# A change to a kernel

A Trainium2 kernel in raw Bass. Each change is traced through the code before it is run; then its result is given, and at the end why.

## The inputs

From the reference program:

~~~python
D_MODEL = 1024
BATCH = 1
SEQ = 512
DEPTH = 2
GRID_W = 64
CTX_LEN = 256
EPS = 1e-6
A_HEADS = 4
A_QK_DIM = 64
A_V_DIM = 2 * A_QK_DIM
B_HEADS = 8
B_HEAD_DIM = 64
A_Q_W = A_HEADS * 2 * A_QK_DIM
A_V_W = A_HEADS * A_V_DIM
B_W = B_HEADS * B_HEAD_DIM
ATTN_SPLITS = [A_Q_W, 2 * A_Q_W, 2 * A_Q_W + A_V_W, 2 * A_Q_W + A_V_W + B_W, 2 * A_Q_W + A_V_W + 2 * B_W]
ATTN_IN_W = 2 * A_Q_W + A_V_W + 3 * B_W
ATTN_OUT_W = A_V_W + B_W
Q_BLOCK = 128
NA_ROWS = 8
NA_COLS = 16
ROPE_BASE = 10000.0
CHUNK = 128
C_GROUPS = 8
C_WIDTH = D_MODEL
C_GROUP_W = C_WIDTH // C_GROUPS
PEER_HEADS = 8
N_KEYS = 128
N_EXPERTS = N_KEYS * N_KEYS
PEER_KEY_DIM = 256
PEER_HALF = PEER_KEY_DIM // 2
PEER_TOPK = 16
PEER_BLOCK = 128
N_ATTN_LAYERS = (DEPTH + 1) // 2
N_CHUNK_LAYERS = DEPTH // 2
kernel_name = "hybrid_diffattn_natten_chunkgmlp_peer_prefix"
_drawn_inputs = setup_inputs
def setup_inputs(seed: int = 0) -> dict:
    key = jax.random.key(seed)
    ks = jax.random.split(key, 26)
    D = D_MODEL
    La, Lc = N_ATTN_LAYERS, N_CHUNK_LAYERS
    def nrm(k, shape, s):
        return jax.random.normal(k, shape, jnp.float32) * s
    return {
        "x": nrm(ks[0], (BATCH, SEQ, D), 1.0),
        "c": nrm(ks[1], (BATCH, D), 1.0),
        "ctx": nrm(ks[2], (BATCH, CTX_LEN, D), 1.0),
        "c_ctx": nrm(ks[3], (D,), 1.0),
        "w_mod": nrm(ks[4], (DEPTH, D, 6 * D), D ** -0.5),
        "b_mod": nrm(ks[5], (DEPTH, 6 * D), 0.02),
        "attn_w_in": nrm(ks[6], (La, D, ATTN_IN_W), D ** -0.5),
        "attn_w_out": nrm(ks[7], (La, ATTN_OUT_W, D), ATTN_OUT_W ** -0.5),
        "lambda_q1": nrm(ks[8], (La, A_QK_DIM), 0.1),
        "lambda_k1": nrm(ks[9], (La, A_QK_DIM), 0.1),
        "lambda_q2": nrm(ks[10], (La, A_QK_DIM), 0.1),
        "lambda_k2": nrm(ks[11], (La, A_QK_DIM), 0.1),
        "subln_g": 1.0 + nrm(ks[12], (La, A_V_DIM), 0.05),
        "na_rpb": nrm(ks[13], (La, B_HEADS, 2 * NA_ROWS - 1, 2 * NA_COLS - 1), 0.5),
        "chunk_w_in": nrm(ks[14], (Lc, D, 2 * C_WIDTH), D ** -0.5),
        "chunk_b_in": nrm(ks[15], (Lc, 2 * C_WIDTH), 0.02),
        "chunk_ln_g": 1.0 + nrm(ks[16], (Lc, C_WIDTH), 0.05),
        "chunk_ln_b": nrm(ks[17], (Lc, C_WIDTH), 0.02),
        "chunk_w_s": nrm(ks[18], (Lc, C_GROUPS, CHUNK, CHUNK), CHUNK ** -0.5),
        "chunk_b_s": 1.0 + nrm(ks[19], (Lc, C_GROUPS, CHUNK), 0.05),
        "chunk_w_out": nrm(ks[20], (Lc, C_WIDTH, D), C_WIDTH ** -0.5),
        "peer_w_query": nrm(ks[21], (DEPTH, D, PEER_HEADS * PEER_KEY_DIM), D ** -0.5),
        "peer_sub_keys": nrm(ks[22], (DEPTH, PEER_HEADS, 2, N_KEYS, PEER_HALF), PEER_HALF ** -0.5),
        "peer_u": nrm(ks[23], (DEPTH, N_EXPERTS, D), D ** -0.5),
        "peer_v": nrm(ks[24], (DEPTH, N_EXPERTS, D), PEER_HEADS ** -0.5),
        "final_norm_g": 1.0 + nrm(ks[25], (D,), 0.05),
    }
def setup_inputs(seed=0):
    import zlib
    import numpy as np
    out = dict(_drawn_inputs(seed))
    spreads = {}
    factors = {'lambda_k1': 5.891, 'lambda_q2': 6.397, 'chunk_b_in': 3.39, 'chunk_ln_b': 4.607}
    for name, (base, spread) in spreads.items():
        noise = np.random.default_rng([zlib.crc32(name.encode()), seed]).standard_normal(out[name].shape)
        drawn = base * np.exp(spread * noise) if base else spread * noise
        out[name] = jnp.asarray(drawn.astype(out[name].dtype))
    for name, factor in factors.items():
        out[name] = (out[name] * factor).astype(out[name].dtype)
    return out
~~~

## The kernel

This version passes the check below. Parts that the changes do not touch are left out, as marked.

~~~python
import math
from contextlib import ExitStack
import numpy as np
import concourse.bass as bass
from concourse import mybir
F32 = mybir.dt.float32
F32R = mybir.dt.float32r
BF16 = mybir.dt.bfloat16
F16 = mybir.dt.float16
U32 = mybir.dt.uint32
ACT = mybir.ActivationFunctionType
ALU = mybir.AluOpType
AX = mybir.AxisListType.X
P = 128
D = 1024
KT = D // P
T = 512
TT = T // P
# ... lines 19 to 21 left out
CW = 512
NMOD = 6 * D // CW
GRID_W = 64
NA_ROWS, NA_COLS = 8, 16
# ... lines 26 to 32 left out
DEPTH = 2
# ... lines 34 to 36 left out
PARTS = 4
# ... lines 38 to 72 left out
def backbone(nc, a, out):
    with ExitStack() as ctx:
        def sb(name, kib, shape, dt=F32):
            return nc.alloc_sbuf_tensor_at(name, shape, dt, offset=BASE + int(kib * 1024))
        def sem(name):
            return ctx.enter_context(nc.semaphore(name))
# ... lines 79 to 81 left out
        ident = sb("ident", 17.25, [P, P])
        iota = sb("iota", 17.75, [P, P])
        cond = sb("cond", 18.25, [P, KT, 2])
        condS = sb("condS", 18.375, [P, KT, 2])
        bmod = sb("bmod", 18.5, [P, DEPTH, 6 * KT])
        fing = sb("fing", 19, [P, KT])
        rinv = sb("rinv", 20, [P, T])
        roots = sb("roots", 20, [P, 2, TT])
        warm = sb("warm", 20.0625, [P, 1])
        bu = sb("bu", 22, [P, KT])
        iota8 = sb("iota8", 22.75, [P, NHI])
        carrier = sb("carrier", 22.6875, [P, 1])
        iota16 = sb("iota16", 22.125, [P, TOPK])
        lamv = sb("lamv", 22.25, [P, 8])
        sublg = sb("sublg", 22.5, [P, 1])
        subg8 = sb("subg8", 22.53125, [P, 1])
        ones_row = sb("ones_row", 19.25, [1, P])
        zero_row = sb("zero_row", 19.75, [1, P], BF16)
        lamtmp = sb("lamtmp", 104, [P, 2, DH])
        lamin = sb("lamin", 23, [P, 4, DH])
        xm = sb("xm", 24, [P, KT, T])
        sq8 = [[sb(f"sq{part}_{k}", at, [P, T]) for k, at in enumerate(places)]
               for part, places in enumerate(((40, 42, 44, 46, 48, 50, 52, 54), (108, 110, 112, 114, 84, 86, 80, 82)))]
        ring = [sb(f"ring{n}", 134 + 16 * n, [P, KT, CW]) for n in range(RING + 1)]
        modw = [sb(f"modw{n}", 182 + 4 * n, [P, KT // PARTS, CW]) for n in range(PARTS)]
        macc = sb("macc", 128, [P, 2, CW])
        modall = sb("modall", 56, [P, 2 * D // CW, KT, CW])
        modrow = sb("modrow", 166, [2, 2 * D // CW, CW])
        rinvc = sb("rinvc", 133, [P, TC])
        sq0 = sb("sq0", 198, [P, 2, T])
        xc = sb("xc", 40, [P, KT, TC])
        ctxT = sb("ctxT", 48, [P, KT, TC])
        qaT = sb("qaT", 56, [P, HA, T])
        kaT = sb("kaT", 64, [P, HA, TK])
        qbT = sb("qbT", 76, [P, HB // 2, T])
        kbT = sb("kbT", 84, [P, HB // 2, TK])
        va = sb("va", 96, [P, KK, CW])
        vb = sb("vb", 108, [P, KK, CW])
        cosT = sb("cosT", 120, [P, T])
        sinT = sb("sinT", 122, [P, T])
        xinhi = sb("xinhi", 166, [P, KT, T], F32R)
        xinlo = sb("xinlo", 24, [P, KT, T], F32R)
        xchi = sb("xchi", 48, [P, KT, TC], F32R)
        xclo = sb("xclo", 40, [P, KT, TC], F32R)
        inhi = [sb(f"inhi{n}", at, [P, CW], F32R) for n, at in enumerate((124, 126, 202, 204))]
        rot = sb("rot", 132, [P, P])
        mask = sb("mask", 132.5, [P, GRID_W])
        ropetmp = sb("ropetmp", 198, [P, T])
        oT = sb("oT", 24, [P, KT, T])
        btab = [sb(f"btab{n}", at, [P, 2, 16, GRID_W]) for n, at in enumerate((40, 174))]
        osq = sb("osq", 54, [P, 2, P])
# ... lines 133 to 135 left out
        ATbuf = [sb(f"ATbuf{n}", at, [P, 2 * TK]) for n, at in enumerate((120, 48))]
        Abuf = [sb(f"Abuf{n}", at, [P, 2 * TK]) for n, at in enumerate((126, 194))]
# ... lines 138 to 143 left out
        lng = sb("lng", 40, [P, D])
        lnb = sb("lnb", 44, [P, D])
        bsb = sb("bsb", 48, [P, KT, P])
        wsT = sb("wsT", 52, [P, KT, P])
        bvrow = sb("bvrow", 56, [1, D])
        bvlo = sb("bvlo", 56, [1, D], F32R)
        bvhi = sb("bvhi", 65, [1, D], F32R)
# ... lines 151 to 155 left out
        vsb = sb("vsb", 72, [P, TT, D])
# ... lines 157 to 163 left out
        qhi_first = [[sb(f"qhi{layer}_{n}", at, [P, KT, P], F32R) for n, at in enumerate(places)]
                     for layer, places in enumerate(((112, 116, 96), (112, 116, 104)))]
        qhi_ring = [sb(f"qhi{n}", at, [P, KT, P], F32R) for n, at in enumerate((96, 100, 104, 28, 32, 36))]
        rdiag = sb("rdiag", 108, [P, TT, P])
        vrow = [sb(f"vrow{n}", at, [P, D]) for n, at in enumerate((60, 64, 68, 182))]
        acc = sb("acc", 74, [P, D])
# ... lines 170 to 175 left out
        ring_lo = [sb(f"ring_lo{n}", 134 + 16 * n, [P, KT, CW], F32R) for n in range(RING + 1)]
# ... lines 177 to 182 left out
        mixhi = [[sb(f"mixhi{part}_{n}", at, [P, CW], F32R) for n, at in enumerate(places)]
                 for part, places in enumerate(((72, 74, 104, 106), (120, 122, 124, 126)))]
        keysT = sb("keysT", 198, [P, HP, NKEY])
        S = sb("S", 108, [P, HP, TT, NKEY])
# ... lines 187 to 191 left out
        Ahot = [sb(f"Ahot{n}", at, [P, 2, TOK, P], F16) for n, at in enumerate((148, 156, 180))]
        Bhot = [sb(f"Bhot{n}", at, [P, TOK, P], F16) for n, at in enumerate((154, 162, 184))]
# ... lines 194 to 209 left out
        Vraw = [sb(f"Vraw{n}", at, [P, D]) for n, at in enumerate((108, 112, 84, 196, 200))]
        Vhi = [sb(f"Vhi{n}", at, [P, D], F32R) for n, at in enumerate((116, 120, 88))]
        Vlo = [sb(f"Vlo{n}", at, [P, D], F32R) for n, at in enumerate((124, 128, 92))]
        act = [sb(f"act{n}", at, [P, TD]) for n, at in enumerate((132, 80, 82, 72))]
        Gin = [sb(f"Gin{n}", at, [P, NCHT, NGRP, CHT]) for n, at in enumerate((166, 96))]
# ... lines 215 to 220 left out
        ps = ctx.enter_context(nc.psum_tensor("ps", [P, 8, T], F32))
        def scores_of(u):
            b = 3 * (u % 2)
            return ps[:, b:b + 3, :].rearrange("p b n -> p (b n)").rearrange("p (m k) -> p m k", m=2)
        turned = ps[:, 6, :]
        o_bank = ps[:, 7, 0:P]
        osums = ps[:, 7, P:P + HA * TT]
        NIN, NOUT, NQ, NGI = 6, 2, 4, 4
        chunks = ([("attn_in", 0, c) for c in range(NIN)] + [("attn_out", 0, c) for c in range(NOUT)]
# ... lines 230 to 232 left out
        W_OUT = NIN
# ... lines 234 to 237 left out
        NFIRST = 2 * D // CW
        NCH = DEPTH * NMOD
        slot_of, landed_by, before = [], [], []
        taken = [[] for _ in range(RING + 1)]
        for n, (kind, layer, c) in enumerate(chunks):
# ... lines 243 to 275 left out
        for c, (name, dst) in enumerate((("rope", qaT), ("rope", kaT), ("v", va), ("copy", qbT), ("copy", kbT),
                                         ("v", vb))):
            if name == "v":
                for tt in range(KK):
                    x, xl, at = (xinhi, xinlo, tt) if tt < TT else (xchi, xclo, tt - TT)
                    use = in_bank()
                    bank = ps[:, use % IN_BANKS, :]
                    in_job(c, use, bank, tokens(c, x, xl, at))
                    in_evicted("copy", use, dst[:, tt, :], bank)
                continue
            for f in range(4):
                use = in_bank()
                bank = ps[:, use % IN_BANKS, :]
                in_job(c, use, bank, columns(c, f, xinhi, xinlo))
                in_evicted(name, use, dst[:, f, 0:T], bank)
            if c in (1, 4):
                for pair in range(2):
                    use = in_bank()
                    bank = ps[:, use % IN_BANKS, :]
                    for f in range(2):
                        in_job(c, use, bank[:, f * TC:(f + 1) * TC], columns(c, 2 * pair + f, xchi, xclo), f)
                    in_evicted("copy", use, dst[:, 2 * pair:2 * pair + 2, T:TK],
                               bank.rearrange("p (f t) -> p f t", f=2))
        ropes = [e[3] for e in in_evict if e[0] == "rope"]
        ROPE_AT = {KT + 1 + 4 * r: r for r in range(2 * HA)}
        def in_read(i):
            c, k = i // KT, i % KT
            return (in_used, c * (KT - 1) + k + 1) if k < KT - 1 else (proj_mm, sum(job[0] <= c for job in in_jobs))
        consts_in = sem("consts_in")
        h_in = sem("h_in")
        ctx_in = sem("ctx_in")
        tab_in = sem("tab_in")
        modall_in = [sem(f"modall_in{c}") for c in range(2 * D // CW)]
        w_in = [sem(f"w_in{n}") for n in range(RING + 1)]
        mod_mm = sem("mod_mm")
# ... lines 311 to 316 stand in the diff
        mod_read = sem("mod_read")
        cond_ready = sem("cond_ready")
        mod_ready = sem("mod_ready")
        dve_step = sem("dve_step")
        lam_sum = sem("lam_sum")
        lam_exp = sem("lam_exp")
        lam_ready = sem("lam_ready")
        sq_ready = sem("sq_ready")
        sq_used = sem("sq_used")
        sq_paired = sem("sq_paired")
        sq_summed = sem("sq_summed")
        sq_added = sem("sq_added")
        ms_ready = sem("ms_ready")
        rms_ready = sem("rms_ready")
        rdiag_ready = sem("rdiag_ready")
        rspread_mm = sem("rspread_mm")
        oms_ready = sem("oms_ready")
        spread_ready = sem("spread_ready")
        spread_mm = sem("spread_mm")
        orms_ready = sem("orms_ready")
# ... lines 337 to 340 left out
        x_ready = sem("x_ready")
# ... lines 342 to 393 left out
        xin_split = sem("xin_split")
# ... lines 395 to 405 left out
        up_mm = sem("up_mm")
        H_ready = sem("H_ready")
        dn_mm = sem("dn_mm")
        dn_last = sem("dn_last")
        dn_added = sem("dn_added")
        gl_in = sem("gl_in")
        bias_hi = sem("bias_hi")
        bias_split = sem("bias_split")
        v_mm = sem("v_mm")
        v_gelu = sem("v_gelu")
        v_normed = sem("v_normed")
        u_mm = sem("u_mm")
        u_gelu = sem("u_gelu")
        sv_mm = sem("sv_mm")
        y_ready = sem("y_ready")
        stored = sem("stored")
        NP1 = PARTS * NFIRST
        mslot = [m % PARTS for m in range(PARTS * NCH)]
        mbefore = [m - PARTS if m - PARTS >= NP1 else None for m in range(PARTS * NCH)]
        mlanded = [16 * (m // PARTS - NFIRST + 1) for m in range(PARTS * NCH)]
# ... lines 426 to 432 stand in the diff
                units.append(("diff", h, qt))
        for h in range(HB // 2):
            for qt in range(TT):
                units.append(("near", h, qt))
        NU = len(units)
        HEAD_END = HA * TT
        K_ORDER = [HA, 0, 1, HA + 1, 2, 3, HA + 2, HA + 3]
        SPLIT_AT = {22: 2, 24: 1, 26: 2, 28: 1, 30: 1}
        MEAN_AT, ROOT_AT, INV_AT = HEAD_END + 1, HEAD_END + 2, HEAD_END + 3
        NORM_AT = {20: 0, 22: 1, 24: 2, 26: 3}
        def maps(u):
            return 1 if units[u][0] == "diff" else 2
        def pieces(u):
            return ((0, 4), (4, KK)) if maps(u) == 1 else ((0, 4), (4, 8), (8, 2 * KK))
        def turned_before(u):
            return sum(len(pieces(w)) for w in range(max(u, 0)))
        sh1, sc1, g1, sh2, sc2, g2 = [KT * n for n in range(6)]
        NORMS = [(hT, T, xm, 0, sh1, sc1, 0), (ctxT, TC, xc, 0, sh1, sc1, 1), (hT, T, xm, 0, sh2, sc2, 0),
                 (hT, T, xm, 1, sh1, sc1, 0), (hT, T, xm, 1, sh2, sc2, 0), (hT, T, xm, None, None, None, 0)]
        PAIRS = (0, 2, 4)
# ... lines 453 to 475 left out
        def query_bank(n):
            return ps[:, (2, 3, 1, 0)[n] if n < 4 else 2 + n % 2, :]
# ... lines 478 to 480 left out
        def up_bank(m):
            return ps[:, m % 2, :]
        def hot_bank(half):
            return ps[:, 2 + half % 4, :]
        def down_bank(d):
            return ps[:, (d + 2) % KT, :]
# ... lines 487 to 506 left out
        def _(sp):
# ... lines 508 to 510 left out
            sp.dma_start(ident[:, :], a["ident"]).then_inc(consts_in, 16)
            def load_chunk(n):
# ... lines 513 to 515 left out
                sp.dma_start(slots[n][:, :, :],
                             a[kind][layer].rearrange("(k p) n -> p k n", p=P)[:, :, c * CW:(c + 1) * CW]
                             ).then_inc(w_in[slot_of[n]], 16)
            sp.dma_start(hT[:, :, :], a["xT"].rearrange("(k p) t -> p k t", p=P)).then_inc(h_in, 16)
            def load_first(c):
                sp.dma_start(modall[:, c, :, :],
                             a["w_mod"][0].rearrange("(k p) n -> p k n", p=P)[:, :, c * CW:(c + 1) * CW]
# ... lines 523 to 529 left out
            def load_mod_part(m):
                if mbefore[m] is not None:
                    sp.wait_ge(mod_read, mbefore[m] - NP1 + 1)
                layer, c, part = m // (PARTS * NMOD), m // PARTS % NMOD, m % PARTS
                rows = KT // PARTS
                sp.dma_start(modw[mslot[m]][:, :, :],
                             a["w_mod"][layer].rearrange("(k p) n -> p k n", p=P)[
                                 :, part * rows:(part + 1) * rows, c * CW:(c + 1) * CW]
# ... lines 538 to 545 left out
            events = [(KT * (c - 1), 1, c) for c in range(2, NIN)]
            events += [(PART_AT[mbefore[m]], 0, m) for m in range(SOON, PARTS * NCH)]
# ... lines 548 to 654 left out
        def _(act_e):
            act_e.wait_ge(consts_in, 64)
            nc.scalar.activation(condS[:, :, :], cond[:, :, :], ACT.Silu).then_inc(cond_ready, 1)
            def norm(n, while_added=None, while_summed=None, while_spread=None):
                stats(n, while_added, while_summed)
                if while_spread is not None:
                    while_spread()
                if NORMS[n][4] is not None:
                    shift(n)
            def stats(n, while_added=None, while_summed=None):
                src, width, dst, layer, sh, sc, who = NORMS[n]
                if n >= 2:
                    nc.scalar.activation(warm[:, :], ones[:, 0:1], ACT.Sqrt)
                for k in range(KT):
                    if k == 2 and while_added is not None:
                        while_added()
                    if n >= 2:
                        added, count = ((h_added, n_mixer[0]), (dn_added, n_peer[0]),
                                        (h_added, n_mixer[1]), (dn_added, n_peer[1]))[n - 2]
                        act_e.wait_ge(added, count - KT + k + 1)
                    nc.scalar.activation(squares(n, k), src[:, k, :], ACT.Square).then_inc(sq_ready, 1)
                if while_summed is not None:
                    while_summed()
                act_e.wait_ge(ms_ready, n + 1)
                if n >= 2:
# ... lines 680 to 688 stand in the diff
                                         bias=mods[:, layer, sh + k, who:who + 1]).then_inc(x_ready, 1)
            def split_mix(i0, i1):
                for i in range(i0, i1):
                    n = MIX[i // KT][0]
                    if i % KT == 0:
                        act_e.wait_ge(w_in[slot_of[n]], landed_by[n])
                    if i >= 4:
                        act_e.wait_ge(*mix_read(i - 4))
# ... lines 697 to 703 stand in the diff
            act_e.wait_ge(ctx_in, 16)
            stats(1, None, lambda: row_to_sbuf(1))
            row_to_sbuf(2)
            def split_in(i):
                n = W_IN + i // KT
                if i % KT == 0:
                    act_e.wait_ge(w_in[slot_of[n]], landed_by[n])
                if i >= 4:
                    act_e.wait_ge(*in_read(i - 4))
# ... lines 713 to 721 stand in the diff
                        if c == i // KT:
                            act_e.wait_ge(proj_mm, done)
                            nc.scalar.copy(dst, bank).then_inc(rope_raw if kind == "rope" else proj_out, 1)
                if i + 4 < NIN * KT:
                    split_in(i + 4)
                if i == 1:
                    shift(1)
            act_e.wait_ge(lam_sum, 1)
            nc.scalar.activation(lamv[:, 2:4], lamv[:, 0:2], ACT.Exp).then_inc(lam_exp, 1)
            def exps(u, m):
                j = 2 * u + m
                if m == 0:
                    act_e.wait_ge(nmax_ready, u + 1)
                    at_least(act_e, probs_ready, u - 1)
                nc.scalar.activation(Ebuf[:, j % 4, :], scores_of(u)[:, m, :], ACT.Exp, bias=nmx[:, j:j + 1],
                                     scale=QK_SCALE, accum_out=zs[:, j:j + 1]).then_inc(exp_done, 1)
            def probsT_out(u, n):
                b0, b1 = pieces(u)[n]
                act_e.wait_ge(probsT_mm, turned_before(u) + n + 1)
                if n == 0:
                    at_least(act_e, av_mm, u - 1)
                nc.scalar.copy(ATbuf[u % 2][:, b0 * P:b1 * P], turned[:, 0:(b1 - b0) * P]).then_inc(probsT_ready, 1)
            def outputs(u):
# ... lines 745 to 747 left out
                nc.scalar.copy(oT[:, f, qt * P:(qt + 1) * P], o_bank).then_inc(o_out, 1)
# ... lines 749 to 752 left out
            def split_rows(n):
                for k in K_ORDER[n:n + 1]:
# ... lines 755 to 758 left out
                    nc.scalar.copy(ohi[:, k, :], oT[:, k, :]).then_inc(o_hi, 1)
            exps(0, 0)
            exps(0, 1)
            for u in range(NU + 1):
# ... lines 763 to 777 left out
                for _ in range(SPLIT_AT.get(u, 0)):
# ... lines 779 to 785 left out
            def split_query(layer, n):
# ... lines 787 to 794 left out
                nc.scalar.copy(qhi_of(layer, n)[:, :, :], ring[slot][:, :, cols]).then_inc(U_hi, 1)
            def queries(layer, n0, n1):
                for n in range(n0, n1):
                    split_query(layer, n)
            def peer_route(layer):
                def scores_out(n):
                    i = layer * HP + n
                    act_e.wait_ge(score_done, i + 1)
                    nc.scalar.copy(S[:, n, :, :].rearrange("p r n -> p (r n)"), ps[:, 4 + n % 2, :]
                                   ).then_inc(S_ready, 1)
                def split_U(m):
# ... lines 806 to 812 left out
                    nc.scalar.copy(Uhi[(HP + m) % 3][:, :, :], Uraw[slot][:, :, cols]).then_inc(U_hi, 1)
                queries(layer, NQ1, 6)
                for n in range(HP):
# ... lines 816 to 818 left out
                    nc.scalar.copy(qT[n % 2][:, :], query_bank(n)).then_inc(q_out, 1)
# ... lines 820 to 862 left out
            def split_V(layer, m):
# ... lines 864 to 866 left out
                nc.scalar.copy(Vhi[m % 3][:, :], Vraw[m % NVRAW][:, :]).then_inc(V_hi, 1)
# ... lines 868 to 872 left out
            def v_out(c):
                for tt in range(TT):
                    act_e.wait_ge(v_mm, c * TT + tt + 1)
                    nc.scalar.activation(vsb[:, tt, c * CW:(c + 1) * CW], ps[:, c * TT + tt, :],
                                         ACT.Gelu_apprx_tanh).then_inc(v_gelu, 1)
            def u_out(c):
                for f in range(4 * c, 4 * c + 4):
                    act_e.wait_ge(u_mm, f + 1)
                    nc.scalar.activation(uT[:, f, :], ps[:, f, :], ACT.Gelu_apprx_tanh,
# ... lines 882 to 887 left out
            nc.scalar.copy(ones_r[:, :], ones_row[:, :])
            nc.scalar.copy(bvhi[:, :], bvrow[:, :]).then_inc(bias_hi, 1)
# ... lines 890 to 893 left out
            split_mix(4 * KT + 4, 5 * KT)
            act_e.wait_ge(var_ready, 1)
            nc.scalar.activation(rstd[:, 0, :], rstd[:, 0, :], ACT.Sqrt).then_inc(std_ready, 1)
            split_mix(5 * KT, 5 * KT + 4)
            u_out(0)
            split_mix(5 * KT + 4, 6 * KT)
            u_out(1)
            split_mix(6 * KT, 6 * KT + 4)
            for k in range(KT):
                act_e.wait_ge(y_ready, k + 1)
                nc.scalar.copy(yhi[:, k, :], yT[:, k, :]).then_inc(y_hi, 1)
            split_mix(6 * KT + 4, 8 * KT)
            norm(4, lambda: queries(1, 0, NQ1))
            peer_route(1)
            peer_dense(1)
            norm(5)
        @block.tensor
        def _(pe):
            def chunk_landed(n):
                pe.wait_ge(w_in[slot_of[n]], landed_by[n])
# ... lines 914 to 920 stand in the diff
                                          ones[:, 0:1], start=True, stop=True)
                mm.then_inc(mod_mm, 1)
            def modulation_rows(n):
                i = FIRST_ORDER[n]
                pe.wait_ge(modall_in[i], 16)
# ... lines 926 to 932 stand in the diff
                i = FIRST_ORDER[n]
                pe.wait_ge(row_out, n + 1)
                for j in range(4):
                    mm = nc.tensor.transpose(first_bank(i)[:, (4 * i + j) * 2:(4 * i + j) * 2 + 2],
                                             modrow[:, n, j * P:(j + 1) * P], ident[0:2, 0:2])
                mm.then_inc(mod_mm, 1)
            def norm(n):
                pe.wait_ge(sq_added, n + 1)
                nc.tensor.matmul(ps[:, NORM_BANK[n], 0:NORMS[n][1]], ones[:, :], squares(n, 0), start=True, stop=True
                                 ).then_inc(sq_used, 1)
            def square_sums(n, j):
                k = SUMMED[j]
                if k in PAIRS:
                    pe.wait_ge(sq_paired, (n - 2) * len(PAIRS) + j + 1)
                else:
                    pe.wait_ge(sq_ready, n * KT + k + 1)
                sums = ps[:, NORM_BANK[n], 0:TT]
                if j == 0:
                    nc.tensor.matmul(sums, zero_row[:, :], zero_row[:, 0:TT], start=True, stop=False)
                for r in range(TT):
                    mm = nc.tensor.matmul(sums[:, r:r + 1], squares(n, k)[:, r * P:(r + 1) * P], ones[:, 0:1],
                                          start=False, stop=(k == KT - 1 and r == TT - 1))
                mm.then_inc(sq_summed, 1)
            def spread_norm(n):
                pe.wait_ge(rdiag_ready, n - 1)
                nc.tensor.matmul(ps[:, R_BANK, :], ones[:, :], rdiag[:, :, :].rearrange("p r t -> p (r t)"),
                                 start=True, stop=True).then_inc(rspread_mm, 1)
            pe.wait_ge(consts_in, 64)
            pe.wait_ge(cond_ready, 1)
            modulation_rows(0)
            norm(0)
            modulation_rows(1)
            pe.wait_ge(ms_ready, 1)
# ... lines 966 to 972 stand in the diff
                nc.tensor.matmul(ps[:, IN_BANKS, :], rot[:, :], ropes[rope], start=True, stop=True
                                 ).then_inc(rope_mm, 1)
            for i in range(NIN * KT):
                c, k = i // KT, i % KT
                pe.wait_ge(in_split, i + 1)
# ... lines 978 to 983 stand in the diff
                        continue
                    if k == 0 and shared != 1 and use >= IN_BANKS:
                        kind, count = bank_user[use - IN_BANKS]
                        pe.wait_ge(rope_raw if kind == "rope" else proj_out, count)
                    if k == 0 and shared == 0:
                        nc.tensor.matmul(ps[:, use % IN_BANKS, :], zero_row[:, :],
                                         zero_row[:, 0:1].to_broadcast([1, T]), start=True, stop=False)
                    for n, (w, x) in enumerate(operands(k)):
                        mm = nc.tensor.matmul(bank, w, x, start=(shared is None and k == 0 and n == 0),
                                              stop=(shared != 0 and k == KT - 1 and n == 2))
                    if k == KT - 1:
# ... lines 995 to 1000 stand in the diff
                    rotate(ROPE_AT[i])
                for n in range(NFIRST, NCH):
                    if MOD_AT[n] == i:
                        modulation(n)
            pe.wait_ge(proj_out, sum(e[0] == "copy" for e in in_evict))
            pe.wait_ge(rope_out, 2 * HA)
            def scores(u):
                kind, h, qt = units[u]
                at_least(pe, exp_done, 2 * (u - 1))
                q, kx = (qaT, kaT) if kind == "diff" else (qbT, kbT)
                for m, c0, c1 in ((0, 0, T), (1, 0, TC), (1, TC, TK), (0, T, TK)):
                    lo = DH * m
                    if (m, c1) == (0, TK):
                        pe.wait_ge(bank_shared, u + 1)
                    mm = nc.tensor.matmul(scores_of(u)[:, m, c0:c1], q[lo:lo + DH, h, qt * P:(qt + 1) * P],
                                          kx[lo:lo + DH, h, c0:c1], start=True, stop=True)
                    if (m, c0) == (1, 0):
                        mm.then_inc(bank_shared, 1)
                mm.then_inc(score_mm, 1)
            def turn(u, n):
# ... lines 1021 to 1023 left out
                for b in range(b0, b1):
                    mm = nc.tensor.transpose(turned[:, (b - b0) * P:(b - b0 + 1) * P],
                                             Abuf[u % 2][:, b * P:(b + 1) * P], ident[:, :])
# ... lines 1027 to 1049 left out
            def spread_roots(u):
                pe.wait_ge(o_out, u - 1)
                pe.wait_ge(spread_ready, NORM_AT[u] + 1)
                nc.tensor.matmul(ps[:, 7, :], ones[:, :], rspread[:, :], start=True, stop=True).then_inc(spread_mm, 1)
# ... lines 1054 to 1071 left out
            def mix_products(g, ready, count, tile, sem, bias=None, after=None):
                for k in range(KT):
                    pe.wait_ge(mix_split, g * KT + k + 1)
                    pe.wait_ge(ready, count + k + 1)
                    for j in range(4):
                        bank = ps[:, g % 2 * 4 + j, :]
                        for i, (w, x) in enumerate(tile(g, k, j)):
# ... lines 1079 to 1101 left out
            def v_bias(g, bank):
                cols = slice((g - 2) * CW, (g - 1) * CW)
# ... lines 1104 to 1106 left out
            def peer_route(layer):
                def key_scores(n):
# ... lines 1109 to 1111 left out
                    for r in range(TT):
                        mm = nc.tensor.matmul(ps[:, 4 + n % 2, r * P:(r + 1) * P], qT[n % 2][:, r * P:(r + 1) * P],
                                              keysT[:, n, :], start=True, stop=True)
                    mm.then_inc(score_done, 1)
                def query(n, k):
                    slot, cols = query_tile(layer, n)
                    hi, lo = qhi_of(layer, n)[:, k, :], ring_lo[slot][:, k, cols]
                    for j, (w, x) in enumerate(((hi, xhi), (hi, xlo), (lo, xhi))):
# ... lines 1120 to 1130 left out
                for n in range(NQ1, HP):
# ... lines 1132 to 1138 left out
                    for late in {3: (0, 1), 4: (2, 3)}.get(n, (n - 1,)):
                        key_scores(late)
                key_scores(HP - 1)
                def turn_picks(r):
# ... lines 1143 to 1145 left out
                    for n in range(4):
                        mm = nc.tensor.transpose(ps[:, 6 + r % 2, n * P:(n + 1) * P],
                                                 pick[r][:, n, :, :].rearrange("p h k -> p (h k)"), ident[:, :])
                    mm.then_inc(pickT_mm, 1)
                def up(m):
# ... lines 1151 to 1157 left out
                    for k in range(KT):
                        hi, lo = Uhi[(HP + m) % 3][:, k, :], Ulo[slot][:, k, cols]
                        for j, (w, x) in enumerate(((hi, xhi), (hi, xlo), (lo, xhi))):
# ... lines 1161 to 1181 left out
            def peer_dense(layer):
                pe.wait_ge(G_out, (layer + 1) * TD // 4)
                pe.wait_ge(pickT_out, (layer + 1) * RD)
                for m in range(NT):
# ... lines 1186 to 1188 left out
                    for d in range(KT):
# ... lines 1190 to 1192 left out
                        for j, (w, x) in enumerate(((Vhi, Hhi), (Vhi, Hlo), (Vlo, Hhi))):
                            mm = nc.tensor.matmul(down_bank(d)[:, P:T], w[m % 3][:, cols], x[m % 3][:, :],
                                                  start=(m == 0 and j == 0), stop=(m == NT - 1 and j == 2))
                        if m == NT - 1:
                            if d == 0:
                                pe.wait_ge(acc_done, (layer + 1) * NPK)
                            mm = nc.tensor.transpose(down_bank(d)[:, 0:P], acc[:, cols], ident[:, :])
# ... lines 1200 to 1224 left out
            for g in range(KT):
                at_least(pe, y_ready, g - 1)
                for tt in range(TT):
                    mm = nc.tensor.matmul(ps[:, 4 + g % 2, tt * P:(tt + 1) * P], vsb[:, tt, g * P:(g + 1) * P],
# ... lines 1229 to 1283 left out
                    gather_act(p)
                for p in range(NPK):
                    gather_V(p)
                    if p + TOPK < NPK:
                        gather_act(p + TOPK)
                for k in PAIRS:
                    pair(2 * layer + 3, k)
            mix_rest(0, 2 * KT)
            peer_rests(0)
            peer_rows(0)
            mix_rest(2 * KT, 6 * KT + 4)
            for k in range(KT):
                pool.wait_ge(y_hi, k + 1)
                nc.gpsimd.tensor_tensor(ylo[:, k, :], yT[:, k, :], yhi[:, k, :].bitcast(F32),
                                        ALU.subtract).then_inc(y_split, 1)
            mix_rest(6 * KT + 4, 8 * KT)
            peer_rests(1)
            peer_rows(1)
        @block.vector
        def _(dve):
# ... lines 1304 to 1310 stand in the diff
                step(nc.vector.scalar_tensor_tensor(
                    out=mods[:, layer, n0:n1, 0:who], in0=sums, scalar=1.0 if first else float(D),
                    in1=bmod[:, layer, n0:n1].unsqueeze(2).to_broadcast([P, n1 - n0, who]),
                    op0=ALU.mult, op1=ALU.add))
                for sc in (sc1, sc2):
                    if n0 <= sc < n1:
                        step(nc.vector.tensor_scalar(mods[:, layer, sc:sc + KT, 0:who],
                                                     mods[:, layer, sc:sc + KT, 0:who], 1.0, None, ALU.add))
            def norm(n):
                stats(n)
                scaled(n)
            def stats(n):
                width, inv = NORMS[n][1], RINV[n]
                if n >= 2:
                    dve.wait_ge(sq_summed, (n - 1) * len(SUMMED))
                    nc.vector.tensor_scalar(roots[:, 0, :], ps[:, NORM_BANK[n], 0:TT], EPS, 1.0 / (D * D),
                                            ALU.add, ALU.mult).then_inc(ms_ready, 1)
                    dve.wait_ge(rms_ready, n + 1)
                    step(nc.vector.reciprocal(roots[:, 1, :], roots[:, 0, :]))
                    nc.vector.tensor_tensor(rdiag[:, :, :], roots[:, 1, :].unsqueeze(2).to_broadcast([P, TT, P]),
                                            ident[:, :].unsqueeze(1).to_broadcast([P, TT, P]), ALU.mult
# ... lines 1332 to 1340 left out
                nc.vector.tensor_scalar(inv[:, 0:width], ps[:, NORM_BANK[n], 0:width], EPS, None, ALU.add
# ... lines 1342 to 1344 left out
            def rest_of_x(n, k, done=xin_split):
                _, _, dst, layer, sh, _, who = NORMS[n]
                hi, lo = SPLIT_AS[n]
                dve.wait_ge(x_ready, n * KT + k + 1)
                nc.vector.scalar_tensor_tensor(out=lo[:, k, :], in0=dst[:, k, :],
                                               scalar=mods[:, layer, sh + k, who:who + 1],
                                               in1=hi[:, k, :].bitcast(F32), op0=ALU.add, op1=ALU.subtract
                                               ).then_inc(done, 1)
            def scaled(n):
                src, width, dst, layer, sh, sc, who = NORMS[n]
                if n >= 2:
                    dve.wait_ge(rspread_mm, n - 1)
                    inv = ps[:, R_BANK, :]
# ... lines 1358 to 1361 left out
                for k in range(KT):
# ... lines 1363 to 1365 left out
                    if split and k >= 1:
                        rest_of_x(n, k - 1, x_split)
                if split:
                    rest_of_x(n, KT - 1, x_split)
            def sum_part(m):
                i, part = m // PARTS, m % PARTS
                if part == 0:
                    at_least(dve, mod_mm, i - 1)
                dve.wait_ge(mod_in[mslot[m]], mlanded[m])
                rows = KT // PARTS
                if part > 0:
                    dve.wait_ge(mod_read, m - NP1)
                for k in range(rows):
                    w, c = modw[mslot[m]][:, k, :], condS[:, part * rows + k, 0:1]
                    if part == 0 and k == 0:
                        ins = nc.vector.tensor_scalar(macc[:, i % 2, :], w, c, None, ALU.mult)
                    else:
                        ins = nc.vector.scalar_tensor_tensor(out=macc[:, i % 2, :], in0=w, scalar=c,
                                                             in1=macc[:, i % 2, :], op0=ALU.mult, op1=ALU.add)
                    if k < rows - 1:
                        step(ins)
                ins.then_inc(mod_read, 1)
            def rest_of_in(i):
                n = W_IN + i // KT
                dve.wait_ge(in_hi, i + 1)
                nc.vector.tensor_tensor(ring_lo[slot_of[n]][:, i % KT, :], slots[n][:, i % KT, :],
                                        inhi[i % 4][:, :].bitcast(F32), ALU.subtract).then_inc(in_split, 1)
            dve.wait_ge(consts_in, 64)
            stats(0)
            step(nc.vector.memset(zero_row[:, :], 0.0))
# ... lines 1396 to 1410 stand in the diff
            nc.vector.tensor_scalar(subg8[:, :], sublg[:, :], (1.0 - LAM_INIT) * D, None, ALU.mult
                                    ).then_inc(lam_sum, 1)
            for i in range(NIN * KT):
                if i + 4 < NIN * KT:
                    rest_of_in(i + 4)
                if i == 1:
                    for k in range(KT):
                        rest_of_x(1, k)
                for m in range(SOON, PARTS * NCH):
                    if PART_AT[m] == i:
                        sum_part(m)
                if i - 1 in ROPE_AT:
                    rope = ROPE_AT[i - 1]
                    dve.wait_ge(rope_mm, rope + 1)
                    step(nc.vector.tensor_tensor(ropetmp[:, :], ps[:, IN_BANKS, :], sinT[:, :], ALU.mult))
                    step(nc.vector.tensor_tensor(ropes[rope], ropes[rope], cosT[:, :], ALU.mult))
                    nc.vector.tensor_tensor(ropes[rope], ropes[rope], ropetmp[:, :], ALU.add).then_inc(rope_out, 1)
            modulation(0, g1, 6 * KT, 1)
            modulation(1, 0, 6 * KT, 1)
            dve.wait_ge(rope_out, 2 * HA)
# ... lines 1431 to 1434 left out
            def maxima(u):
# ... lines 1436 to 1446 left out
                else:
# ... lines 1448 to 1457 left out
                    if qt == TT - 1:
                        dve.sem_inc(bias_used, 1)
# ... lines 1460 to 1478 left out
            def mean_squares():
                dve.wait_ge(osum_mm, HEAD_END)
                nc.vector.tensor_scalar(oms[:, 0, :], osums, float(D // P), EPS, ALU.mult, ALU.add
                                        ).then_inc(oms_ready, 1)
            def spread(h):
                roots = oms[:, 0, h * TT:(h + 1) * TT].unsqueeze(2).to_broadcast([P, TT, P])
                nc.vector.tensor_tensor(rspread[:, :].rearrange("p (r t) -> p r t", r=TT), roots,
                                        ident[:, :].unsqueeze(1).to_broadcast([P, TT, P]), ALU.mult
                                        ).then_inc(spread_ready, 1)
            def normed(h):
                dve.wait_ge(spread_mm, h + 1)
                nc.vector.scalar_tensor_tensor(out=oT[:, h, :], in0=oT[:, h, :], scalar=subg8[:, :],
                                               in1=ps[:, 7, :], op0=ALU.mult, op1=ALU.mult).then_inc(o_normed, 1)
# ... lines 1492 to 1499 left out
            for u in range(NU):
# ... lines 1501 to 1511 left out
                for _ in range(SPLIT_AT.get(u - 1, 0)):
# ... lines 1513 to 1517 left out
            def add_projection(layer):
                for f in range(KT):
                    dve.wait_ge(h_mm, layer * KT + f + 1)
                    nc.vector.scalar_tensor_tensor(out=hT[:, f, :], in0=ps[:, f, :],
# ... lines 1522 to 1526 left out
            def peer_route(layer):
                def picks(r):
# ... lines 1529 to 1576 left out
                    for half, keys in enumerate((key1[:, :, :], chosen[:, 2, :, :])):
# ... lines 1578 to 1608 left out
                def turned(r):
                    tile = layer * RD + r - 1
                    dve.wait_ge(pickT_mm, tile + 1)
                    nc.vector.tensor_copy(pickT[r][:, :, :].rearrange("p n t -> p (n t)"), ps[:, 6 + r % 2, :]
# ... lines 1613 to 1664 left out
                if layer == 0:
                    step(nc.vector.tensor_tensor_reduce(
                        out=eq[:, 0, 0:PH, :].rearrange("p j k -> p (j k)"), in0=ident[:, :],
# ... lines 1668 to 1750 left out
            for tt in range(TT):
                for c in range(2):
                    last = nc.vector.bn_stats(bnst[:, tt, c, :], vsb[:, tt, c * CW:(c + 1) * CW])
# ... lines 1754 to 1765 left out
            for g in range(KT):
                dve.wait_ge(sv_mm, g + 1)
                at_least(dve, y_ready, g - 1)
                step(nc.vector.tensor_tensor(svb[:, g % 2, :].rearrange("p (n t) -> p n t", n=TT),
                                             ps[:, 4 + g % 2, :].rearrange("p (n t) -> p n t", n=TT),
# ... lines 1771 to 1778 left out
def constants():
# ... lines 1780 to 1790 left out
    first = np.clip(col - NA_COLS // 2, 0, GRID_W - NA_COLS)[:, None]
    key = np.arange(GRID_W)[None, :]
    mask = np.where((key >= first) & (key < first + NA_COLS), 0.0, MASKED).astype(f)
    return {
        "ones": np.full((P, P), 1.0 / D, f), "ident": np.eye(P, dtype=f),
# ... lines 1796 to 1803 left out
def layout(i):
# ... lines 1805 to 1810 left out
    arrays = {
# ... lines 1812 to 1815 left out
        "gate_in": np.concatenate([i["chunk_w_in"][:, :, D:], i["chunk_w_in"][:, :, :D]], axis=2),
# ... lines 1817 to 1820 left out
        "bu": columns_of(i["chunk_b_in"][0, :D]), "bv": i["chunk_b_in"][:, D:],
# ... lines 1822 to 1824 left out
        "UT": U.transpose(0, 1, 4, 3, 2), "V": i["peer_v"].reshape(DEPTH, NG, 2, P, D),
# ... lines 1826 to 1829 left out
def kernel(**inputs):
# ... lines 1831 to 1838 left out
    out = nc.dram_tensor("out_T", (D, T), F32, kind="ExternalOutput").ap()
# ... lines 1840 to 1842 left out
~~~

## The check

Each version is built for the chip and then run in the instruction-level simulator with its race detector on. The run must end, and the outputs must be finite and agree with the reference within bounds. A version can fail by a data race, a semaphore race, a deadlock, NaN or inf, wrong values, a read of memory that it has not written, or a refusal by the build. The simulator fills memory that was never written with NaN and refuses most reads of bytes that still belong to an earlier tile.

## Change 1, to the kernel above

~~~diff
--- before.py
+++ after.py
@@ -311,6 +311,7 @@
         row_mm = sem("row_mm")
         row_out = sem("row_out")
         FIRST_ORDER = (2, 3, 0, 1)
+        ROW_BANK = (0, 1, 2, 4)
         def first_bank(i):
             return ps[:, 7 if i >= 2 else 5, :]
         mod_in = [sem(f"mod_in{n}") for n in range(PARTS)]
@@ -426,7 +427,7 @@
         SOON = NP1 + PARTS
         PART_AT = {m: -1 if m < SOON else 1 + (m - SOON) * (NIN * KT - 4) // (PARTS * NCH - SOON)
                    for m in range(NP1, PARTS * NCH)}
-        MOD_AT = {i: min(max(PART_AT[PARTS * i + PARTS - 1] + 3, 2), NIN * KT - 1) for i in range(NFIRST, NCH)}
+        MOD_AT = {i: min(max(PART_AT[PARTS * i + PARTS - 1] + 3, 6), NIN * KT - 1) for i in range(NFIRST, NCH)}
         units = []
         for h in range(HA):
             for qt in range(TT):
@@ -680,9 +681,9 @@
                     nc.scalar.activation(roots[:, 0, :], roots[:, 0, :], ACT.Sqrt).then_inc(rms_ready, 1)
                 else:
                     nc.scalar.activation(RINV[n][:, 0:width], RINV[n][:, 0:width], ACT.Sqrt).then_inc(rms_ready, 1)
-            def shift(n):
+            def shift(n, k0=0, k1=KT):
                 src, width, dst, layer, sh, sc, who = NORMS[n]
-                for k in range(KT):
+                for k in range(k0, k1):
                     act_e.wait_ge(x_scaled, n * KT + k + 1)
                     to = SPLIT_AS[n][0] if n in SPLIT_AS else dst
                     nc.scalar.activation(to[:, k, :], dst[:, k, :], ACT.Identity,
@@ -697,7 +698,7 @@
                     nc.scalar.copy(mixhi_of(i)[:, :], slots[n][:, mix_row(i), :]).then_inc(mix_hi, 1)
             def row_to_sbuf(n):
                 act_e.wait_ge(row_mm, n + 1)
-                nc.scalar.copy(modrow[:, n, :], ps[0:2, n, :]).then_inc(row_out, 1)
+                nc.scalar.copy(modrow[:, n, :], ps[0:2, ROW_BANK[n], :]).then_inc(row_out, 1)
             nc.scalar.activation(warm[:, :], ones[:, 0:1], ACT.Sqrt)
             act_e.wait_ge(h_in, 16)
             stats(0, None, lambda: row_to_sbuf(0))
@@ -713,9 +714,11 @@
                 nc.scalar.copy(inhi[i % 4][:, :], slots[n][:, i % KT, :]).then_inc(in_hi, 1)
             for i in range(4):
                 split_in(i)
+            act_e.wait_ge(mod_ready, 1)
+            shift(0, 0, KT // 2)
             row_to_sbuf(3)
-            act_e.wait_ge(mod_ready, 1)
-            shift(0)
+            act_e.wait_ge(mod_ready, 2)
+            shift(0, KT // 2, KT)
             for i in range(NIN * KT):
                 if i % KT == KT - 1:
                     for kind, c, done, dst, bank in in_evict:
@@ -914,7 +917,7 @@
             def modulation(i):
                 pe.wait_ge(mod_read, PARTS * (i - NFIRST + 1))
                 if i == NFIRST:
-                    pe.wait_ge(mod_ready, 1)
+                    pe.wait_ge(mod_ready, 2)
                 for j in range(4):
                     col = (4 * i + j) * 2
                     mm = nc.tensor.matmul(ps[:, 7, col:col + 1], macc[:, i % 2, j * P:(j + 1) * P],
@@ -926,7 +929,7 @@
                 for k in range(KT):
                     if k == 2 and n > 0:
                         modulation_columns(n - 1)
-                    mm = nc.tensor.matmul(ps[0:2, n, :], condS[:, k, :], modall[:, i, k, :],
+                    mm = nc.tensor.matmul(ps[0:2, ROW_BANK[n], :], condS[:, k, :], modall[:, i, k, :],
                                           start=(k == 0), stop=(k == KT - 1))
                 mm.then_inc(row_mm, 1)
             def modulation_columns(n):
@@ -966,7 +969,6 @@
             norm(1)
             modulation_rows(2)
             modulation_rows(3)
-            modulation_columns(3)
             def rotate(rope):
                 pe.wait_ge(rope_raw, rope + 1)
                 at_least(pe, rope_out, rope)
@@ -978,6 +980,7 @@
                 if c == 0:
                     pe.wait_ge(xin_split, k + 1)
                 elif i == KT:
+                    pe.wait_ge(mod_ready, 2)
                     pe.wait_ge(xin_split, 2 * KT)
                 for job_c, use, bank, operands, shared in in_jobs:
                     if job_c != c:
@@ -995,6 +998,8 @@
                         mm.then_inc(proj_mm, 1)
                 if k < KT - 1:
                     mm.then_inc(in_used, 1)
+                if i == 0:
+                    modulation_columns(3)
                 if i in ROPE_AT:
                     if ROPE_AT[i] == 0:
                         pe.wait_ge(tab_in, 16 * 12)
@@ -1304,7 +1309,7 @@
             step = Chain(dve, dve_step)
             def modulation(layer, n0, n1, who):
                 first = layer == 0 and n1 <= g1
-                dve.wait_ge(mod_mm, NCH if not first else 2 if n0 == sc1 else NFIRST)
+                dve.wait_ge(mod_mm, NCH if not first else {sc1: 2, sh1: 3}.get(n0, NFIRST))
                 col = 2 * 6 * KT * layer
                 bank = first_bank(n0 // 4) if first else ps[:, 7, :]
                 sums = bank[:, col + 2 * n0:col + 2 * n1].rearrange("p (n w) -> p n w", w=2)[:, :, 0:who]
@@ -1396,15 +1401,18 @@
             stats(1)
             modulation(0, sc1, g1, 2)
             scaled(0)
+            modulation(0, sh1, sh1 + KT // 2, 2)
+            dve.sem_inc(mod_ready, 1)
+            for k in range(KT // 2):
+                rest_of_x(0, k)
+                rest_of_in(k)
             scaled(1)
-            for i in range(4):
-                rest_of_in(i)
+            modulation(0, sh1 + KT // 2, sc1, 2)
+            dve.sem_inc(mod_ready, 1)
+            for k in range(KT // 2, KT):
+                rest_of_x(0, k)
             for m in range(NP1, SOON):
                 sum_part(m)
-            modulation(0, sh1, sc1, 2)
-            dve.sem_inc(mod_ready, 1)
-            for k in range(KT):
-                rest_of_x(0, k)
             dve.wait_ge(tab_in, 16 * 12)
             step(nc.vector.tensor_tensor(lamtmp[:, :, :], lamin[:, 0:4:2, :], lamin[:, 1:4:2, :], ALU.mult))
             step(nc.vector.tensor_reduce(lamv[:, 0:2], lamtmp[:, :, :], AX, ALU.add))
~~~

### Trace

1. The diff, hunk by hunk.
   - `ROW_BANK = (0, 1, 2, 4)`: row 3 moves from PSUM bank 3 to bank 4.
   - `MOD_AT`: the floor rises from 2 to 6.
   - `shift(n, k0, k1)`: takes a range of k; touches the split operand, `mods`, `x_ready`.
   - `row_to_sbuf`: reads through `ROW_BANK`; writes `modrow[:, n, :]`.
   - ScalarE preamble: waits `mod_ready` 1, runs `shift(0, 0, 4)`, then `row_to_sbuf(3)`, then waits `mod_ready` 2 and runs `shift(0, 4, 8)`.
   - PE `modulation`: waits `mod_ready` 2.
   - PE `modulation_rows`: writes through `ROW_BANK`.
   - PE: `modulation_columns(3)` moves from before the projections to the end of trip i == 0.
   - PE at i == KT: adds a wait for `mod_ready` 2.
   - VectorE `modulation`: `mod_mm` counts of 2, 3 or 4 by n0.
   - VectorE preamble: two half-width sh1 modulations, two increments, and `rest_of_x`/`rest_of_in` reordered around `scaled(1)`.

2. Do the `mod_mm` counts match the columns read? `FIRST_ORDER` is (2, 3, 0, 1), and each `modulation_columns(n)` increments once. After n = 2, chunk 0 is complete and the count is 3. `modulation(0, 0, 4, 2)` has n0 = 0 and waits 3; it reads bank 5, columns 0 to 7, which chunk 0 wrote at (4·0+j)·2. The second call has n0 = 4 and waits NFIRST = 2·1024/512 = 4; it reads columns 8 to 15 from `first_bank(1)`, bank 5. With n0 = sc1 = 8 the count is 2, from bank 7. Counts and columns agree.

3. Can PE's columns for chunk 1 write bank 5 while VectorE reads chunk 0 there? The Trainium skill's PSUM page says two engines on one bank and quadrant collide even at disjoint columns. PE waits `row_out` 4; that comes from `row_to_sbuf(3)`, which follows ScalarE's wait for `mod_ready` 1. VectorE issues `dve.sem_inc(mod_ready, 1)` after a `step(...)`. A step must wait for its instruction, because other steps feed a following dependent instruction directly, as in the rope sequence. The read therefore finishes before PE's write, so bank 5 is safe here.

4. Is there a wait cycle? VectorE's first half needs `mod_mm` 3; `modulation_columns(2)` inside `modulation_rows(3)` needs `row_out` 3, from `row_to_sbuf(2)`, which precedes the four `split_in` calls. ScalarE then passes `mod_ready` 1, sets `x_ready` to 4 and copies row 3 once `row_mm` is 4. VectorE can finish `rest_of_x(0, 0)` to `rest_of_x(0, 3)`, so `xin_split` lets PE run i == 0, given `in_split` 1 from the interleaved `rest_of_in(0)`. PE then passes `row_out` 4 and issues the last columns; VectorE gets `mod_mm` 4 and increments `mod_ready` to 2. ScalarE resumes `shift(0, 4, 8)`. No cycle appears in the printed waits.

5. Banks in the first projection trips. The c = 0 jobs take four banks starting from the first use, presumably 0 to 3; row 3 now sits in bank 4. Rows 0 to 2 have been copied before the projection, since `modulation_columns(2)` waited for `row_out` 3. At i == KT the wait for `mod_ready` 2 holds back later banks until row 3 and bank 5 have been read. `IN_BANKS`, `in_bank` and `NORM_BANK` are left out, so bank 4 against the norm bank cannot be settled.

6. The moved order on ScalarE puts writes of the split operand before the last row copy. Do the two share SBUF bytes? The declarations are:
   - `modrow = sb("modrow", 166, [2, 2 * D // CW, CW])`: 4 rows of 512 × 4 B = 2 KiB each, so 166 to 174 KiB on partitions 0 and 1. Row 3 is 172 to 174 KiB.
   - `xinhi = sb("xinhi", 166, [P, KT, T], F32R)`: 8 slices of 2 KiB, 166 to 182 KiB. Slice k = 3 is 172 to 174 KiB.
   
   Both offsets pass through the same `BASE + int(kib * 1024)`. `modrow[:, 3, :]` and `xinhi[0:2, 3, :]` are the same bytes.

7. Does `shift(0)` write `xinhi`? `SPLIT_AS` is left out, but `shift` writes `SPLIT_AS[n][0]`, `rest_of_x` reads that as `hi` and signals `xin_split`, and PE's jobs multiply `xinhi` and `xinlo` after waiting for `xin_split`. The low half `xinlo` lies at 24 KiB, over `xm`, the dst of norm 0. So the hi tensor of norm 0 is `xinhi`.

8. The old order was `row_to_sbuf(3)`, then the wait for `mod_ready` 1. That increment came after a modulation needing `mod_mm` 4, hence after PE's transposes of row 3. Only then did `shift(0)` overwrite the row buffer. The aliasing was closed by that chain.

9. The new order, by hand. First `shift(0, 0, 4)`: k = 0, 1, 2 write 166 to 172 KiB. Rows 0 to 2 were transposed by PE before `mod_mm` 3, and `mod_ready` 1 follows that, so those three writes are ordered. For k = 3, ScalarE writes `xinhi[:, 3, :]` and raises `x_ready` to 4. Next, `row_to_sbuf(3)` waits only `row_mm` 4 and writes `modrow[:, 3, :]`, replacing `xinhi[0:2, 3, :]` with modulation sums. No later instruction rewrites that slice: `shift(0, 4, 8)` covers 174 to 182 KiB.

10. Is the clobbering write ordered with readers of `xinhi[:, 3, :]`? VectorE's `rest_of_x(0, 3)` reads it as in1 after `dve.wait_ge(x_ready, n * KT + k + 1)`, that is 4. Between that read and the row copy there is no wait in either direction: `row_to_sbuf(3)` depends on PE's `row_mm`, and VectorE does not wait for `row_out` until after its own first-half loop. ScalarE's write and VectorE's read of the same bytes on partitions 0 and 1 are unordered on every schedule.

11. What would the values be? PE reads slice 3 at i = 3, after it waited for `row_out` 4 at i == 0, so it always sees the clobbered hi part on partitions 0 and 1. If VectorE read first, the low part belongs to the original hi, and hi + lo is wrong. If it read last, the low part compensates approximately. On a chip, finite wrong values are thus also possible.

12. Remaining places. `shift(1)` at i == 1 follows `mod_ready` 2. PE's `modulation` raises its wait to 2, matching the two increments. The half loops of `rest_of_x` give the k order 0 to 7, so `xin_split` keeps meaning the slice number; `rest_of_in(0..3)` still precedes `rest_of_in(4)`. `modall` ends its use with `modulation_rows(3)`, before any projection.

13. Weighing: the counts, bank 5 and waits hold. The row copy moved behind half of `shift(0)` breaks the shared bytes at 172 to 174 KiB: ScalarE's write of `modrow` row 3 and VectorE's read of `xinhi` slice 3 have nothing between them. The race detector should meet this before any output is compared. The forecast is a data race.

Verdict before the run: it fails with a data race (chance of passing: 4 in 100).

### Result

The version failed with a data race.

~~~text
RaceCondition: Single-core race (core 0)
WRITE(modrow_99) without proper synchronization with prior op READ(xinhi_112) which is DVE instruction #37, but this WRITE is only synchronized with DVE instructions through #30.
Prior Instruction I-28720 : DVE TensorScalarPtr wait:S[x_ready]>=4 out=[dt.float32r@xinlo_113_set+1536:[[4096, 128], [1, 512]]] in=[dt.float32@xm_72_set+1536:[[4096, 128], [1, 512]], dt.float32@mods_50_set+6:[[192, 128], [1, 1]], dt.float32@xinhi_112_set+1536:[[4096, 128], [1, 512]]] op0=AluOpType.add reverse0=False op1=AluOpType.subtract reverse1=False apply_transpose=False is_tensor_scalar_addr=False is_scalar_tensor_tensor=True is_tensor_tensor_scan=False negate_second_output=False  update:S[xin_split]++1
Current Instruction I-2531 : ACT TensorCopy wait:S[row_mm]>=4 out=[dt.float32@modrow_99_set+1536:[[2048, 2], [1, 512]]] in=[dt.float32@ps_set+2048:[[4096, 2], [1, 512]]]  update:S[row_out]++1
~~~

## Trying a fix

Step 10, on the bytes step 6 found: `modrow_99` is written by ACT I-2531 after `row_mm` 4, while `xinhi_112` slice 3 (`+1536`) is read by DVE #37. ACT is synchronized through #30 only. Slice 3 must wait for `mod_ready` 2, on both engines.

~~~diff
--- before.py
+++ after.py
@@ -716,8 +716,8 @@
                 split_in(i)
             act_e.wait_ge(mod_ready, 1)
-            shift(0, 0, KT // 2)
+            shift(0, 0, KT // 2 - 1)
             row_to_sbuf(3)
             act_e.wait_ge(mod_ready, 2)
-            shift(0, KT // 2, KT)
+            shift(0, KT // 2 - 1, KT)
             for i in range(NIN * KT):
                 if i % KT == KT - 1:
@@ -1404,11 +1404,12 @@
             modulation(0, sh1, sh1 + KT // 2, 2)
             dve.sem_inc(mod_ready, 1)
-            for k in range(KT // 2):
+            for k in range(KT // 2 - 1):
                 rest_of_x(0, k)
                 rest_of_in(k)
+            rest_of_in(KT // 2 - 1)
             scaled(1)
             modulation(0, sh1 + KT // 2, sc1, 2)
             dve.sem_inc(mod_ready, 1)
-            for k in range(KT // 2, KT):
+            for k in range(KT // 2 - 1, KT):
                 rest_of_x(0, k)
             for m in range(NP1, SOON):
~~~

Slices 0 to 2 cover only rows whose transposes precede `mod_mm` 3. Slice 3 now follows `mod_mm` 4, so row 3 is copied and transposed first. VectorE defers `rest_of_x(0, 3)` past the second increment, which avoids a wait cycle; PE trip 0 needs only `xin_split` 1. `rest_of_in` keeps its order. The left-out bank tables remain the main risk, so a pass is likely. Chance of passing: 88 in 100.

The patched version passed the check.

The run confirms that the patched order ends without a race and within the bounds; the patched version was not run on a chip. The patch cures the fault and gives up the early start of slice 3, in `shift` and in `rest_of_x`. In the try, "must wait for `mod_ready` 2, on both engines" is too strong: VectorE raises that count itself, and its read waits for `x_ready` 4. No hunk was tested alone.

## Why change 1 failed

The rule is that accesses of two engines to the same bytes, at least one of them a write, must be ordered by a wait or a chain of waits; the Trainium skill's overview calls unsynchronized concurrent access to the same memory a real hazard. Before the change, the old `mod_ready` 1 came after `mod_mm` 4, so `shift(0)` started after row 3 was transposed. A chip could meet the fault too: PE multiplies the overwritten hi part, and an earlier VectorE read leaves hi and lo mismatched (values not run). A wait that only put VectorE's read before the row copy would not be enough, since PE reads slice 3 after `row_out` 4.

The trace in hindsight. Steps 6 to 10 decided it, and they hold: the shared 172 to 174 KiB, the old chain through `mod_mm` 4, and the missing wait. Where step 10 speaks of VectorE and `row_out`, the printed wait is for `mod_mm` 4, which PE raises after its wait for `row_out` 4.

The message confirms the inference of step 7, made without `SPLIT_AS`: the instruction waiting for `x_ready` 4 reads `xinhi`, writes `xinlo` and takes `xm` as in0.

Step 5 left bank 4 against `NORM_BANK` open and used "presumably 0 to 3" for the first banks. Step 3 inferred the wait inside `Chain`, which is left out. The patched version keeps `ROW_BANK`, the `mod_mm` counts and the two half modulations, and splits the shift and `rest_of_x` three to five, so the check accepts these on its run. The mismatched values of step 11 were not run.

To carry over. When an engine's write to a scratch row is moved past writes to a tensor that shares its SBUF bytes, compute both byte ranges slice by slice. Then find the waits that put the moved write and the last read of the scratch row before the first write of the overlapping slice, as the patch does, or that put the moved write after the last reader of that slice.
